# A change to a kernel

A Trainium2 kernel in raw Bass. Each change is traced through the code before it is run; then its result is given, and at the end why.

## The inputs

From the reference program:

~~~python
D_MODEL = 1024
BATCH = 1
SEQ = 256
DEPTH = 1
FOX_HEADS = 8
FOX_HEAD_DIM = 64
FOX_WIDTH = FOX_HEADS * FOX_HEAD_DIM
RET_HEADS = 4
RET_HEAD_DIM = 128
RET_WIDTH = RET_HEADS * RET_HEAD_DIM
MIX_WIDTH = FOX_WIDTH + RET_WIDTH
D_FF = 4 * D_MODEL
Q_BLOCK = 128
RET_CHUNK = 128
ROPE_BASE = 10000.0
EPS = 1e-6
N_MOD = 6
IN_COLS = 4 * FOX_WIDTH + FOX_HEADS + 4 * RET_WIDTH
DEPTH_2 = 2
NSA_HEADS = 8
NSA_KV_GROUPS = 2
NSA_HPG = NSA_HEADS // NSA_KV_GROUPS
NSA_HEAD_DIM = 64
NSA_WIDTH = NSA_HEADS * NSA_HEAD_DIM
NSA_KV_WIDTH = NSA_KV_GROUPS * NSA_HEAD_DIM
NSA_N_KV = 6
CMP_BLOCK = 32
CMP_STRIDE = 16
SEL_BLOCK = 64
SEL_TOP_N = 16
WINDOW = 512
NSA_QBLOCK = 64
POOL_WINDOWS = (2, 4, 8, 16)
POOL_GROUPS = len(POOL_WINDOWS)
POOL_WIDTH = D_MODEL - NSA_WIDTH
POOL_GROUP_DIM = POOL_WIDTH // POOL_GROUPS
A_IN = NSA_WIDTH + NSA_N_KV * NSA_KV_WIDTH + 3 * NSA_HEADS + POOL_WIDTH
GLA_HEADS = 4
GLA_KEY_WIDTH = D_MODEL // 2
GLA_VAL_WIDTH = D_MODEL
GLA_GATE_RANK = 16
def setup_inputs(seed=0):
    out = dict(first_inputs(seed))
    for name, value in second_inputs(seed + 1).items():
        if name != "x":
            out[name + "_2"] = value
    return out
def setup_inputs(seed=0):
    import zlib
    import numpy as np
    out = dict(_drawn_inputs(seed))
    spreads = {}
    factors = {'q_norm_gain': 8.0,
     'k_norm_gain': 8.0,
     'fox_out_gain': 8.0,
     'ret_out_gain': 7.239,
     'a_cmp_pos_2': 7.672,
     'a_cmp_b1_2': 54.69,
     'c_gate_b_2': 5.543}
    for name, (base, spread) in spreads.items():
        noise = np.random.default_rng([zlib.crc32(name.encode()), seed]).standard_normal(out[name].shape)
        drawn = base * np.exp(spread * noise) if base else spread * noise
        out[name] = __import__('jax').numpy.asarray(drawn.astype(out[name].dtype))
    for name, factor in factors.items():
        out[name] = (out[name] * factor).astype(out[name].dtype)
    return out
~~~

## The kernel

This version passes the check below. Parts that the changes do not touch are left out, as marked.

~~~python
from contextlib import ExitStack
import concourse.bass as bass
from concourse import mybir
F32 = mybir.dt.float32
F32R = mybir.dt.float32r
BF16 = mybir.dt.bfloat16
ACT = mybir.ActivationFunctionType
ALU = mybir.AluOpType
AX = mybir.AxisListType.X
P = 128
D = 1024
S = 256
NT = S // P
KC = D // P
# ... lines 15 to 23 left out
BLK = 4
KPT = 2
FFB = 256
MLP_STEPS = FF // FFB
MLP_TILES = 4 * MLP_STEPS
# ... lines 29 to 32 left out
A_IN = [(512, 512), (0, 512), (1024, 280), (1304, 512)]
# ... lines 34 to 38 left out
T_AIN = T_MLP0 + MLP_TILES
T_AOUT = T_AIN + BLK * len(A_IN)
# ... lines 41 to 73 left out
def units(n):
    return 4 * (n - 1) - (4 if n > 4 else 0)
# ... lines 76 to 85 left out
NCMP = 15
HC = 8 * NCMP
# ... lines 88 to 112 left out
    decay = np.zeros((P, 4, S), np.float64)
# ... lines 114 to 118 left out
    bands = np.zeros((P, 4, 384), np.float64)
# ... lines 120 to 130 left out
def block_program(nc, dram, out):
    with ExitStack() as ctx:
        def sb(name, shape, dt=F32):
            return ctx.enter_context(nc.sbuf_tensor(name, shape, dt))
        def sem(name):
            return ctx.enter_context(nc.semaphore(name))
# ... lines 137 to 141 left out
        hT_hi, hT_lo = hT[:, :, 0, :], hT[:, :, 1, :]
        acc = sb("acc", [P, 6 * D])
        rows = sb("rows", [P, 2, D])
        proj = sb("proj", [P, NT, 3072])
        qT = sb("qT", [P, 2 * D])
        kT = sb("kT", [P, 2 * D])
        uhi = sb("uhi", [P, 2, 512], F32R)
        ulo = sb("ulo", [P, 2, 512], F32R)
        sc = sb("sc", [P, 2, 512])
# ... lines 151 to 157 stand in the diff
        identb = sb("identb", [P, P], BF16)
# ... lines 159 to 169 stand in the diff
        bfor = sb("bfor", [P, 8])
        junk = sb("junk", [P, 1])
# ... lines 172 to 174 left out
        bn = sb("bn", [P, NT, 16])
        nhalf = sb("nhalf", [P, 8])
# ... lines 177 to 183 stand in the diff
        dec = sb("dec", [P, 4, 4])
        PJ = ctx.enter_context(nc.psum_tensor("PJ", [P, 4, 512], F32))
        AT = ctx.enter_context(nc.psum_tensor("AT", [P, 4, 512], F32))
        ident = cst[:, C_ID:C_ID + P]
        raw_full = [sem(f"raw_full{i}") for i in range(RAW)]
        hi_done = sem("hi_done")
        raw_done = sem("raw_done")
        w_used = sem("w_used")
        half_done = sem("half_done")
        prod_done = sem("prod_done")
        bank_free = [sem("bank_free0"), sem("bank_free1")]
        ld_c, ld_cst, ld_row, ld_tab, ld_sel, ld_sm = [sem(n) for n in (
# ... lines 196 to 209 left out
        tr_done, hThi_done, hTlo_done = sem("tr_done"), sem("hThi_done"), sem("hTlo_done")
        wsm_hi_done, wsm_done = sem("wsm_hi_done"), sem("wsm_done")
        dseq, aseq = sem("dseq"), sem("aseq")
        gt_sig = sem("gt_sig")
        ffT_mm, ffT_done, ff_mm, ff_abs, ff_ln, ff_done, cum_mm, cum_done = [sem(n) for n in (
            "ffT_mm", "ffT_done", "ff_mm", "ff_abs", "ff_ln", "ff_done", "cum_mm", "cum_done")]
        qk_norm, hd_tr, hd_done = sem("qk_norm"), sem("hd_tr"), sem("hd_done")
        at_mm, at_max, at_exp, at_tr, at_trd, at_pv, at_out = [sem(n) for n in (
            "at_mm", "at_max", "at_exp", "at_tr", "at_trd", "at_pv", "at_out")]
        rope_done, rt_tr, rt_done, rs_mm, rp_done, rv_mm = [sem(n) for n in (
            "rope_done", "rt_tr", "rt_done", "rs_mm", "rp_done", "rv_mm")]
        x_upd = sem("x_upd")
        up_out, uhi_done, ulo_done, usq, up_mm, up_tr = [sem(n) for n in (
# ... lines 223 to 228 stand in the diff
        ct_tr, ct_done, cv_mm, pm_mm, pm_done, py_mm, pl_hi, pl_lo, at_w, on_hi, on_lo = [sem(n) for n in (
            "ct_tr", "ct_done", "cv_mm", "pm_mm", "pm_done", "py_mm", "pl_hi", "pl_lo", "at_w", "on_hi", "on_lo")]
        ld_mix, ld_nsm, ld_nsa, ld_gla = sem("ld_mix"), sem("ld_nsm"), sem("ld_nsa"), sem("ld_gla")
        aT_mm, aT_done, z_mm, z_abs, z_ln, loga_done, b_mm, eb_done, kz_done = [sem(n) for n in (
            "aT_mm", "aT_done", "z_mm", "z_abs", "z_ln", "loga_done", "b_mm", "eb_done",
            "kz_done")]
        g_tr, g_trd, ga_mm, ga_done, up_st, st_done, go_mm = [sem(n) for n in (
            "g_tr", "g_trd", "ga_mm", "ga_done", "up_st", "st_done", "go_mm")]
        stored = sem("stored")
        def bank(pb, t):
            if pb == 2:
                return AT[:, 2 + t, :]
            return PJ[:, 2 * (1 - pb if pb < 2 else pb % 2) + t, :]
        B_IN, B_OUT = 0, 8
        B_MLP0, B_AIN = 10, 12
        B_AOUT, B_MLP1, B_CIN = 16, 18, 20
# ... lines 245 to 247 left out
        RQ, RK = RG, FK
        VCB, PCT, CSB = 1816, 2328, 2584
# ... lines 250 to 258 stand in the diff
        NF = len(GRP)
        up_banks = lambda j: slice(0, 2) if j % 2 else slice(2, 4)
# ... lines 261 to 263 left out
        def rows_of(t):
            return slice(t * P, (t + 1) * P)
# ... lines 266 to 269 left out
        u4 = lambda a: a[:, :, :].rearrange("p a (b s) -> p (a b) s", b=2)
# ... lines 271 to 369 left out
        def _(pool):
# ... lines 371 to 376 left out
            def bcast(dst, src):
                return pool.dma_start(dst, src.unsqueeze(0).broadcast_to([P, src.shape[0]]))
# ... lines 379 to 386 left out
            nc.gpsimd.memset(kT[64:P, :], 0.0).then_inc(acc_zero, 1)
            pool.wait_ge(h0_lo, KC)
            pool.wait_ge(acc_zero, 4)
            nc.gpsimd.memset(qT[64:P, :], 0.0).then_inc(acc_zero, 1)
            pool.wait_ge(acc_zero, 5)
            pool.dma_start(qT[64:72, :], dram["sel_c"]).then_inc(ld_sel, 16)
            pool.dma_start(kT[96:104, :], dram["sel_c"]).then_inc(ld_sel, 16)
            for c in (S_FQ, S_FK):
                rsqrt(c, 8)
                rsqrt(c + 8, 8)
# ... lines 397 to 410 stand in the diff
                bcast(rows[:, 1, :], dram[b][n // 2]).then_inc(ld_row, 16)
            load_ln(0)
            rsqrt(S_N2, 1)
# ... lines 414 to 423 stand in the diff
            pool.dma_start(acc[:, KPOS:KPOS + 32].rearrange("p (i m) -> p i m", i=2),
# ... lines 425 to 430 left out
            pool.wait_ge(pl_lo, 4)
            pool.wait_ge(on_lo, 2)
            bcast(acc[:, GB:GB + 512], dram["c_gate_b_2"][0]).then_inc(ld_gla, 16)
            bcast(acc[:, NG:NG + 256], dram["c_norm_g_2"][0]).then_inc(ld_gla, 16)
# ... lines 435 to 456 left out
        def _(act):
            order = [0]
            def link(ins):
                order[0] += 1
                ins.then_inc(aseq, 1)
                act.wait_ge(aseq, order[0])
# ... lines 463 to 581 left out
            act.dma_start(bfor[:, :], dram["b_forget"].broadcast_to([P, 8])).then_inc(ld_sm, 16)
# ... lines 583 to 590 left out
            act.wait_ge(ld_sm, 64)
            nc.scalar.activation(qkgain[:, 2:3], qkgain[:, 0:1], ACT.Copy, scale=0.125).then_inc(cast_done, 1)
# ... lines 593 to 599 stand in the diff
                nc.scalar.activation(lf[:, 3, :], lf[:, 2, :], ACT.Ln, bias=1.0).then_inc(ff_ln, 1)
            def head_squares(b):
                act.wait_ge(w_used, T_IN + 10 + b)
                for t in range(NT):
                    if b > 0:
                        act.wait_ge(sc_free, 2 * (b - 1) + t + 1)
                    nc.scalar.activation(sc[:, t, :], bank(b, t), ACT.Square).then_inc(sq_done, 1)
            def minus_cum():
                act.wait_ge(cum_mm, 1)
                act.wait_ge(acc_zero, 4)
                nc.scalar.activation(kT[64:72, :].rearrange("r (h s) -> r h s", h=8),
                                     AT[64:72, 1, 0:S].unsqueeze(1).broadcast_to([8, 8, S]), ACT.Copy,
                                     scale=-1.0).then_inc(cum_done, 1)
            def probs_out(n):
                act.wait_ge(at_tr, n + 1)
                if n >= 2:
                    act.wait_ge(at_pv, n - 1)
                nc.scalar.activation(prT[:, n % 2, :], AT[:, 2, :], ACT.Copy).then_inc(at_trd, 1)
            def heads_out(f):
# ... lines 619 to 625 left out
                nc.scalar.activation(dst[:, 4 * j:4 * j + 4, rows_of(t)],
                                     AT[0:64, 2 + f % 2, :].rearrange("d (h s) -> d h s", h=4), ACT.Copy,
                                     scale=gain).then_inc(hd_done, 1)
            def block_out(pb, s_end, col, n=512, scale=1.0):
                act.wait_ge(w_used, s_end)
                for t in range(NT):
                    nc.scalar.activation(proj[:, t, col:col + n], bank(pb, t)[:, 0:n], ACT.Copy, scale=scale)\
                        .then_inc(bank_free[pb % 2], 1)
            def exps(n):
                br, t, heads = GROUPS[n]
                act.wait_ge(at_max, n + 1)
                if n >= 2:
                    act.wait_ge(at_tr, n - 1)
                w = 512 // len(heads)
                for u, h in enumerate(heads):
                    ins = nc.scalar.activation(pr[:, n % 2, u * w:(u + 1) * w], AT[:, S_BANK[n], u * w:(u + 1) * w],
                                               ACT.Exp, bias=nmax[:, n % 2, u:u + 1],
                                               accum_out=rsum[:, t, 8 * br + h:8 * br + h + 1])
                ins.then_inc(at_exp, 1)
# ... lines 645 to 711 left out
            mod_row_out(5)
            hi_to(T_AIN + 1)
# ... lines 714 to 719 stand in the diff
                    nc.scalar.activation(
# ... lines 721 to 727 stand in the diff
                b = AT[0:n, 2 if f == 7 else 2 + f % 2, :]
                nc.scalar.activation(dst, b if len(dst.shape) == 2 else b.rearrange("d (h s) -> d h s", h=4),
# ... lines 730 to 739 stand in the diff
                ins.then_inc(c_z, 1)
            def gelu_exp():
                act.wait_ge(c_e, 1)
                nc.scalar.activation(gel[:, 3, :], gel[:, 2, :], ACT.Exp, scale=-GELU_C).then_inc(c_gel, 1)
            def branch_gates():
                act.wait_ge(bank_free[0], 2 * ((B_AIN + 2) // 2) + 2)
                nc.scalar.activation(proj[:, :, N_GT:N_GT + 24], proj[:, :, N_GT:N_GT + 24], ACT.Exp,
                                     scale=-1.0).then_inc(gate_exp, 1)
            def cmp_exp():
                act.wait_ge(cs_sub, 1)
                nc.scalar.activation(proj[:, 0, CSB:CSB + 240], proj[:, 0, CSB:CSB + 240], ACT.Exp).then_inc(cs_exp, 1)
            def cmp_out():
                act.wait_ge(ct_tr, 1)
                nc.scalar.activation(proj[0:HC, 0, PCT:PCT + S], AT[0:HC, 0, 0:S], ACT.Copy).then_inc(ct_done, 1)
            def u_out():
                act.wait_ge(w_used, T_AIN + 16)
                for t in range(NT):
                    nc.scalar.activation(proj[:, t, N_U:N_U + 512], bank(B_AIN + 3, t), ACT.Copy).then_inc(bank_free[1], 1)
            def means_out():
                for k in range(2):
                    act.wait_ge(pm_mm, k + 1)
                    nc.scalar.activation(proj[:, 1, RT_ + 512 * k:RT_ + 512 * (k + 1)], PJ[:, k, :],
                                         ACT.Copy).then_inc(pm_done, 1)
# ... lines 763 to 769 stand in the diff
                act.wait_ge(cv_mm, 1)
                act.wait_ge(w_used, T_AOUT)
                nc.scalar.activation(hT_hi[:, 0:4, rows_of(t)], AT[:, NSA_O[t], :].rearrange("p (c s) -> p c s", c=4),
                                     ACT.Copy).then_inc(on_hi, 1)
# ... lines 774 to 787 stand in the diff
            tiles(T_AOUT, T_AOUT + 4, {
                0: [lambda: exps(14)], 1: [lambda: exps(15)], 2: [lambda: exps(16)],
# ... lines 790 to 862 left out
        def _(dve):
            order = [0]
            def link(ins):
                order[0] += 1
                ins.then_inc(dseq, 1)
                dve.wait_ge(dseq, order[0])
# ... lines 869 to 1070 left out
            def maxima(n):
                u = len(GROUPS[n][2])
                dve.wait_ge(at_mm, n + 1)
                if n >= 2:
                    dve.wait_ge(at_exp, n - 1)
                nc.vector.tensor_reduce(nmax[:, n % 2, 0:u], AT[:, S_BANK[n], :].rearrange("p (u k) -> p u k", u=u),
                                        AX, ALU.max, negate=True).then_inc(at_max, 1)
            def probs_out(n):
                dve.wait_ge(at_tr, n + 1)
                if n >= 2:
                    dve.wait_ge(at_pv, n - 1)
                nc.vector.tensor_copy(prT[:, n % 2, :], AT[:, 2, :]).then_inc(at_trd, 1)
# ... lines 1083 to 1094 left out
                variance(col, n, width)
            def fox_final(t):
# ... lines 1097 to 1109 stand in the diff
                    cos = cst[:, C_COS + P * t:C_COS + P * (t + 1)].unsqueeze(1).broadcast_to([P, 4, P])
                    sin = cst[:, C_SIN + P * t:C_SIN + P * (t + 1)].unsqueeze(1).broadcast_to([P, 4, P])
# ... lines 1112 to 1116 left out
                    ins.then_inc(bank_free[b % 2], 1)
                    dve.wait_ge(bank_free[b % 2], 2 * (b // 2) + t + 1)
# ... lines 1119 to 1128 stand in the diff
                    variance(S_RO + 4 * t, 4, P)
                dve.wait_ge(hd_tr, 8)
# ... lines 1131 to 1193 left out
            for t in range(NT):
                for h in range(2):
                    add_gated(B_MLP0, t, h, (T_AIN, T_AIN), mod(5)).then_inc(src_ready, 1)
                for j in range(2):
                    quarter_lo(3, 2 * t + j)
# ... lines 1199 to 1205 stand in the diff
                        own = slice(64 * a, 64 * a + 64)
                        src = kT[own, i * 512:(i + 1) * 512].rearrange("d (g c j) -> d j g c", g=2, j=16)
                        dst = acc[own, KB + 480 * i:KB + 480 * (i + 1)].rearrange("d (b m g c) -> d b m g c", b=2, m=8, g=2)
                        for b in range(2):
                            pos = acc[own, KPOS + 16 * i + 8 * b:KPOS + 16 * i + 8 * b + 8]
# ... lines 1211 to 1216 stand in the diff
                link(ts(gel[:, 1, :], gel[:, 1, :], 0.044715, 1.0, ALU.mult, ALU.add))
                tt(gel[:, 2, :], gel[:, 1, :], gel[:, 0, :], ALU.mult).then_inc(c_e, 1)
            def gelu_end():
# ... lines 1220 to 1223 left out
                nc.vector.tensor_copy(proj[0:64, 1, GVR:GVR + HC].rearrange("e (g a c) -> e g a c", g=2, a=4),
                                      gel[:, 5, 30:60].rearrange("e (g c) -> e g c", g=2).unsqueeze(2).broadcast_to(
# ... lines 1226 to 1232 stand in the diff
            gate_of = proj[:, :, N_GT:N_GT + 24].rearrange("p t (h b) -> p t h b", b=3)
            def gates_out():
# ... lines 1235 to 1239 left out
            cs = csf.rearrange("p (t h c) -> p t h c", t=NT, h=8)
            csr = csf.rearrange("p (r c) -> p r c", c=NCMP)
            m01 = cst[:, C_M01:C_M01 + 30].rearrange("p (t c) -> p t c", t=NT).unsqueeze(2).broadcast_to([P, NT, 8, NCMP])
# ... lines 1243 to 1249 stand in the diff
            def cmp_probs():
                dve.wait_ge(cs_exp, 1)
# ... lines 1252 to 1257 left out
                tt(csr, csr, wide(cred[:, 2, :], NCMP), ALU.mult).then_inc(cs_p, 1)
            def weigh(n):
                br, t, heads = GROUPS[n]
                dve.wait_ge(at_exp, n + 1)
                h = slice(8 * br + heads[0], 8 * br + heads[-1] + 1)
                v = rinv[:, t, h]
                link(ts(v, rsum[:, t, h], 1e-30, None, ALU.max))
                link(nc.vector.reciprocal(v, v))
                link(tt(v, v, gate_of[:, t, heads[0]:heads[-1] + 1, 1 + br], ALU.mult))
                p_ = pr[:, n % 2, :].rearrange("p (u k) -> p u k", u=len(heads))
                tt(p_, p_, wide(v, 512 // len(heads)), ALU.mult).then_inc(at_w, 1)
            def nsa_lo(t):
                dve.wait_ge(on_hi, t + 1)
                tt(hT_lo[:, 0:4, rows_of(t)], AT[:, NSA_O[t], :].rearrange("p (c s) -> p c s", c=4),
                   hT_hi[:, 0:4, rows_of(t)].bitcast(F32), ALU.subtract).then_inc(on_lo, 1)
# ... lines 1273 to 1286 stand in the diff
            }, range(12, 15))
            tiles(T_AOUT, T_AOUT + 4, {
# ... lines 1289 to 1399 left out
        def _(pe):
# ... lines 1401 to 1419 left out
            def tile_part(o, s, t, hi, lo, k0, n=512, start=False, stop=False):
                for kk in range(KPT):
                    w = slice(512 * kk, 512 * kk + n)
                    ins = three(o[:, 0:n], hi[:, k0 + kk, rows_of(t)], lo[:, k0 + kk, rows_of(t)], whi[:, s % SPL, w],
                                wlo[:, s % SPL, w], start and kk == 0, stop and kk == KPT - 1)
                return ins
# ... lines 1426 to 1436 left out
            def first_block(pb, s0, stage, turn1):
                for t in range(NT):
# ... lines 1439 to 1443 left out
                    for i in range(BLK):
                        if i % 2 == 0:
                            pe.wait_ge(hTlo_done, units(stage) + 2 * t + i // 2 + 1)
                        if t == 0:
                            pe.wait_ge(raw_done, raw_of(s0 + i) + 1)
# ... lines 1449 to 1461 stand in the diff
                s = s0 + 4 + q
# ... lines 1463 to 1465 left out
                if t == NT - 1:
                    ins.then_inc(w_used, 1)
# ... lines 1468 to 1476 left out
            def small(n, done):
                for k in range(KC):
                    mm(AT[0:2 * n, 0, 0:S], wsm2[:, k, 0:2 * n], hT_hi[:, k, :], start=k == 0, stop=False,
                       skip_group_check=True)
                    ins = mm(AT[0:n, 0, 0:S], wsm2[:, k, 0:n], hT_lo[:, k, :], start=False, stop=k == KC - 1,
                             skip_group_check=True)
# ... lines 1483 to 1490 left out
            def mlp(m, s0, pb, stage, src, early=None, spare=None):
# ... lines 1492 to 1573 left out
                for t in range(NT):
# ... lines 1575 to 1578 left out
                    for j, f, h in parts:
# ... lines 1580 to 1590 left out
                        elif t == NT - 1 and h == 1:
                            ins.then_inc(w_used, 1)
                        elif t == NT - 1 and last:
                            ins.then_inc(half_done, 1)
            def softmax_scores(n):
                br, t, heads = GROUPS[n]
                fox = n < NF
# ... lines 1598 to 1600 left out
                kw = P * (t + 1)
                n_heads = len(heads)
# ... lines 1603 to 1613 stand in the diff
                if n == 0:
                    pe.wait_ge(hd_done, 8)
                if n >= NF:
                    pe.wait_ge(at_w, n - NF + 1)
# ... lines 1618 to 1806 left out
                mod_bcast(5, 2)
            mlp(0, T_MLP0, B_MLP0, 2, from_q, quarters(3, from_x, (0, 1)), gate_f_row)
# ... lines 1809 to 1829 stand in the diff
                    pe.wait_ge(kb_done, i + 1)
                    for m in range(16):
                        ins = mm(AT[0:64, 0, 32 * i:32 * i + 30], acc[:, 1024 * i + 64 * m:1024 * i + 64 * (m + 1)],
                                 acc[:, KB + 480 * i + 30 * m:KB + 480 * i + 30 * (m + 1)], start=m == 0, stop=m == 15)
# ... lines 1834 to 1850 stand in the diff
                for t in range(NT):
                    ins = nc.tensor.transpose(AT[0:HC, 0, t * P:(t + 1) * P], proj[:, 0, CSB + HC * t:CSB + HC * (t + 1)],
# ... lines 1853 to 1858 left out
            def cmp_values():
                pe.wait_ge(ct_done, 1)
                for t in range(NT):
                    for c in range(4):
                        ins = mm(AT[:, NSA_O[t], c * P:(c + 1) * P], proj[0:HC, 0, VCB + c * P:VCB + (c + 1) * P],
                                 proj[0:HC, 0, PCT + t * P:PCT + (t + 1) * P], start=started(t, {0, 1}), stop=False,
                                 skip_group_check=True)
# ... lines 1866 to 1876 stand in the diff
                pe.wait_ge(at_trd, n + 1)
# ... lines 1878 to 1882 left out
                for e in range(2):
# ... lines 1884 to 1887 left out
                    else:
                        for kt in range(NT):
                            ins = mm(o[:, c0:c0 + P], proj[:, kt, v0:v0 + 64],
                                     prT[:, n % 2, (2 * e + kt) * P:(2 * e + kt + 1) * P], start=started(t, {e}),
                                     stop=br == 1 and kt == 1, skip_group_check=True)
                ins.then_inc(at_pv, 1)
# ... lines 1894 to 1905 stand in the diff
                pe.wait_ge(pm_done, 2)
# ... lines 1907 to 1911 left out
            S_, T_, V_ = nsa_scores, nsa_probs, nsa_values
            between = {
                4: [lambda: nsa_transposes(0), lambda: nsa_transposes(1)], 5: [lambda: nsa_transposes(2)],
                7: [compress], 8: [lambda: nsa_transposes(3), lambda: nsa_transposes(4)],
                9: [lambda: nsa_transposes(5), lambda: nsa_transposes(6), compress2],
# ... lines 1917 to 1923 stand in the diff
            }
            mixer(B_AIN, T_AIN, 3, quarters(3, from_x, (2, 3), [(mod_row, 8)]), [n for _, n in A_IN], between)
            between = {0: [lambda: V_(11), lambda: T_(12), lambda: S_(14)],
                       1: [lambda: V_(12), lambda: T_(13), lambda: S_(15)],
                       2: [lambda: V_(13), lambda: T_(14), lambda: S_(16)],
                       3: [lambda: V_(14), lambda: T_(15), lambda: S_(17)]}
# ... lines 1930 to 1936 stand in the diff
            out_tile(B_AOUT, T_AOUT, 0, 0, 0)
            V_(15)
# ... lines 1939 to 2037 left out
def kernel(**inputs):
# ... lines 2039 to 2043 left out
    arrays, dram = {}, {}
    for name, a in list(((n, inputs[n]) for n in _INS)) + list(constants().items()):
        a = _np.ascontiguousarray(a)
        arrays[f"in_{name}_dram"] = a
        dram[name] = nc.dram_tensor(f"in_{name}_dram", a.shape, _mybir.dt.from_np(a.dtype), kind="ExternalInput").ap()
# ... lines 2049 to 2052 left out
~~~

## The check

Each version is built for the chip and then run in the instruction-level simulator with its race detector on. The run must end, and the outputs must be finite and agree with the reference within bounds. A version can fail by a data race, a semaphore race, a deadlock, NaN or inf, wrong values, a read of memory that it has not written, or a refusal by the build. The simulator fills memory that was never written with NaN and refuses most reads of bytes that still belong to an earlier tile.

## Change 1, to the kernel above

~~~diff
--- before.py
+++ after.py
@@ -151,7 +151,7 @@
         pr = sb("pr", [P, 2, 512])
         prT = sb("prT", [P, 2, 512])
         cst = sb("cst", [P, C_SBUF])
-        tab = sb("tab", [P, 1536])
+        kst = sb("kst", [P, 4, 512], F32R)
         blocks4 = lambda a: a.rearrange("p (b s) -> p b s", b=4)
         u_slot = lambda j: (blocks4(uhi[:, j % 2, :]), blocks4(ulo[:, j % 2, :])) if j < MLP_STEPS - 1 else \
             (hT_hi[:, 0:4, P:], hT_lo[:, 0:4, P:])
@@ -159,11 +159,11 @@
         negb = sb("negb", [P, P], BF16)
         wsm = sb("wsm", [P, KC, 16])
         wsm2 = sb("wsm2", [P, KC, 32], F32R)
-        lfT = sb("lfT", [16, S])
+        lfT = rows[0:16, 1, 0:S]
         cvec = sb("cvec", [P, 4, KC])
         pscale = sb("pscale", [P, 4])
         fgain = acc[:, 0:512]
-        rgain = tab[:, 1024:1536]
+        decay, rgain, bands = kT[:, 0:1024], kT[:, 1024:1536], qT[:, 0:1536]
         modc = sb("modc", [P, 4 * BLK])
         xT = qT[:, :].rearrange("p (k s) -> p k s", k=KC)
         qkgain = sb("qkgain", [64, 3])
@@ -177,7 +177,8 @@
         nmax = sb("nmax", [P, 2, 4])
         rsum = sb("rsum", [P, NT, 16])
         rinv = sb("rinv", [P, NT, 16])
-        nsm = sb("nsm", [64, 194])
+        nsm = sb("nsm", [64, 258])
+        kcst = sb("kcst", [P, 2, 2, 16], F32R)
         gel = sc[0:64, 0, 0:360].rearrange("p (a b) -> p a b", a=6)
         cred = sb("cred", [P, 4, 16])
         aT = sc[0:32, 1, 0:S]
@@ -223,6 +224,7 @@
             "up_out", "uhi_done", "ulo_done", "usq", "up_mm", "up_tr")]
         cross_out = sem("cross_out")
         gate_exp = sem("gate_exp")
+        nt_lo, kc_hi = sem("nt_lo"), sem("kc_hi")
         nt_tr, nt_done, kb_done, c_mm, c_z, c_e, c_gel, c2_mm, c2_done, cs_mm, cs_sub, cs_exp, cs_p = [sem(n) for n in (
             "nt_tr", "nt_done", "kb_done", "c_mm", "c_z", "c_e", "c_gel", "c2_mm", "c2_done", "cs_mm", "cs_sub",
             "cs_exp", "cs_p")]
@@ -250,9 +252,13 @@
         RT_, GVR = 1816, 2840
         N_U = 1304
         N_GT = 1280
-        KB, KPOS, POOLW, KDUP = 2048, 3008, 5056, 1304
+        KB, KPOS, POOLW, KDUP = 2048, 3008, 5632, 1304
+        QD, KD = 3040, 5088
+        K_HI = (2, 0)
         LOGA, ST, GB, NG, GW2 = 0, 1024, 4096, 4608, 4864
         S_N1, S_FQ, S_FK, S_FO, S_RO, S_N2, S_LN, S_GO = 0, 2, 18, 34, 50, 58, 62, 70
+        q_stack = lambda h: (uhi, ulo)[h // 4][:, :, :].rearrange("p a s -> p (a s)")[:, S * (h % 4):S * (h % 4 + 1)]
+        q_tile = lambda j, t: (uhi, ulo)[j][:, :, :].rearrange("p a (b s) -> p (a b) s", b=2)[:, :, t * P:(t + 1) * P]
         GRP = [(0, [0, 1, 2, 3]), (0, [4, 5, 6, 7]), (1, [0, 1]), (1, [2, 3]), (1, [4, 5]), (1, [6, 7])]
         HEAD_ORDER = [0, 1, 4, 5, 2, 3, 6, 7]
         GROUPS = [(br, t, heads) for br in (0, 0, 1) for t, heads in GRP]
@@ -397,14 +403,14 @@
             pool.wait_ge(mod_mm, 4)
             pool.dma_start(cst[:, C_MIX:], dram["const_c"][:, C_MIX:C_SBUF]).then_inc(ld_mix, 16)
             bcast(fgain, dram["fox_out_gain"].rearrange("a h d -> (a h d)")).then_inc(ld_mix, 16)
-            bcast(rgain, dram["ret_out_gain"].rearrange("a h d -> (a h d)")).then_inc(ld_mix, 16)
-            pool.dma_start(tab[:, 0:1024], dram["decay_c"]).then_inc(ld_mix, 16)
             for t in range(NT):
                 rsqrt(S_FO + 8 * t, 8)
+            pool.wait_ge(at_mm, NF)
+            pool.dma_start(decay, dram["decay_c"]).then_inc(ld_tab, 16)
+            bcast(rgain, dram["ret_out_gain"].rearrange("a h d -> (a h d)")).then_inc(ld_tab, 16)
             for t in range(NT):
                 rsqrt(S_RO + 4 * t, 4)
             pool.wait_ge(src_ready, units(2))
-            pool.dma_start(tab[:, :], dram["bands_c"]).then_inc(ld_tab, 16)
             def load_ln(n):
                 g, b = (("ln1_g_2", "ln1_b_2"), ("ln2_g_2", "ln2_b_2"))[n % 2]
                 bcast(rows[:, 0, :], dram[g][n // 2]).then_inc(ld_row, 16)
@@ -414,10 +420,13 @@
             rsqrt(S_N2 + 1, 1)
             pool.dma_start(nsm[:, 64:66], dram["a_cmp_b1_2"][0].rearrange("i e -> e i"),
                            allow_slow_non_contiguous=True).then_inc(ld_nsm, 16)
-            pool.dma_start(nsm[:, 66:194].rearrange("e (i d) -> e i d", i=2),
-                           dram["a_cmp_w2_2"][0].rearrange("i e d -> e i d")).then_inc(ld_nsm, 16)
+            for c in range(2):
+                pool.dma_start(nsm[:, 66 + 64 * c:130 + 64 * c], dram["a_cmp_w2_2"][0][0]).then_inc(ld_nsm, 16)
+            pool.dma_start(nsm[:, 194:258], dram["a_cmp_w2_2"][0][1]).then_inc(ld_nsm, 16)
             pool.dma_start(pscale[:, :], dram["a_pool_scale_2"].rearrange("a (g d) -> d (a g)", d=P),
                            allow_slow_non_contiguous=True).then_inc(ld_nsm, 16)
+            pool.wait_ge(tr_done, units(3))
+            pool.dma_start(bands, dram["bands_c"]).then_inc(ld_tab, 16)
             pool.wait_ge(src_ready, units(4))
             pool.dma_start(acc[:, 0:KB].rearrange("p (i m e) -> p i m e", i=2, m=16),
                            dram["a_cmp_w1_2"][0].rearrange("i (m p) e -> p i m e", p=P)).then_inc(ld_nsa, 16)
@@ -593,7 +602,7 @@
             nc.scalar.activation(wsm2[:, :, 0:8], wsm[:, :, 0:8], ACT.Copy).then_inc(wsm_hi_done, 1)
             def ff_turned():
                 act.wait_ge(ffT_mm, 1)
-                nc.scalar.activation(lfT[:, :], AT[0:16, 0, 0:S], ACT.Copy).then_inc(ffT_done, 1)
+                nc.scalar.activation(lfT, AT[0:16, 0, 0:S], ACT.Copy).then_inc(ffT_done, 1)
             def ff_logs():
                 act.wait_ge(ff_abs, 1)
                 link(nc.scalar.activation(lf[:, 2, :], lf[:, 1, :], ACT.Exp, scale=-1.0))
@@ -714,6 +723,22 @@
             for q in range(4):
                 quarter_hi(3, q)
                 hi_to(T_AIN + 3) if q == 1 else None
+            def keys_twice(src, t):
+                nc.scalar.activation(acc[:, KD + 256 * t:KD + 256 * (t + 1)].rearrange("p (g a d) -> p g a d", g=2, a=2),
+                                     src.rearrange("p (g d) -> p g d", g=2).unsqueeze(2).broadcast_to([P, 2, 2, 64]), ACT.Copy)
+            def queries_out():
+                act.wait_ge(w_used, T_AIN + 8)
+                for t in range(NT):
+                    nc.scalar.activation(
+                        acc[:, QD + D * t:QD + D * (t + 1)].rearrange("p (h a d) -> p h a d", h=8, a=2),
+                        bank(B_AIN + 1, t).rearrange("p (h d) -> p h d", h=8).unsqueeze(2).broadcast_to([P, 8, 2, 64]),
+                        ACT.Copy, scale=0.125).then_inc(bank_free[(B_AIN + 1) % 2], 1)
+            def window_out():
+                act.wait_ge(w_used, T_AIN + 12)
+                for t in range(NT):
+                    keys_twice(bank(B_AIN + 2, t)[:, 0:128], t)
+                    nc.scalar.activation(proj[:, t, 1152:1304], bank(B_AIN + 2, t)[:, 128:280], ACT.Copy)\
+                        .then_inc(bank_free[B_AIN % 2], 1)
             def keys_out():
                 act.wait_ge(w_used, T_AIN + 4)
                 for t in range(NT):
@@ -721,7 +746,8 @@
                         proj[:, t, KDUP:KDUP + 512].rearrange("p (c a d) -> p c a d", c=4, a=2),
                         bank(B_AIN, t)[:, 0:256].rearrange("p (c d) -> p c d", c=4).unsqueeze(2).broadcast_to([P, 4, 2, 64]),
                         ACT.Copy)
-                    nc.scalar.activation(proj[:, t, 768:1024], bank(B_AIN, t)[:, 256:512], ACT.Copy)\
+                    keys_twice(bank(B_AIN, t)[:, 256:384], t)
+                    nc.scalar.activation(proj[:, t, 896:1024], bank(B_AIN, t)[:, 384:512], ACT.Copy)\
                         .then_inc(bank_free[B_AIN % 2], 1)
             def nt_out(f, dst, n=64):
                 act.wait_ge(nt_tr, f + 1)
@@ -730,10 +756,10 @@
                                      ACT.Copy).then_inc(nt_done, 1)
             def q_out(f):
                 t, j = (f - 3) // 2, (f - 3) % 2
-                nt_out(f, qT[0:64, :].rearrange("d (h s) -> d h s", h=8)[:, 4 * j:4 * j + 4, rows_of(t)])
+                nt_out(f, q_tile(j, t), P)
             def hidden_bias():
                 act.wait_ge(c_mm, 1)
-                act.wait_ge(ld_nsm, 48)
+                act.wait_ge(ld_nsm, 80)
                 for i in range(2):
                     ins = nc.scalar.activation(gel[:, 0, 30 * i:30 * i + 30], AT[0:64, 0, 32 * i:32 * i + 30], ACT.Identity,
                                                bias=nsm[:, 64 + i:65 + i])
@@ -763,7 +789,7 @@
             def pooled_hi():
                 for g in range(4):
                     act.wait_ge(py_mm, g // 2 + 1)
-                    nc.scalar.activation(u4(uhi)[:, g, :], PJ[:, 2 + g // 2, (g % 2) * S:(g % 2 + 1) * S], ACT.Copy,
+                    nc.scalar.activation(hT_hi[:, 4 + g, :], PJ[:, 2 + g // 2, (g % 2) * S:(g % 2 + 1) * S], ACT.Copy,
                                          scale=pscale[:, g:g + 1]).then_inc(pl_hi, 1)
             def nsa_hi(t):
                 act.wait_ge(at_pv, PV_DONE[1][t])
@@ -774,14 +800,14 @@
             tiles(T_AIN, T_AOUT, {
                 3: [keys_out],
                 4: [lambda f=f: nt_out(f, kT[:, f * 512:(f + 1) * 512], P) for f in range(2)],
-                5: [lambda: nt_out(2, kT[0:64, 1024:1536])],
-                7: [lambda: block_out(B_AIN + 1, T_AIN + 8, 0, scale=0.125), hidden_bias],
+                5: [lambda: nt_out(2, kst[:, K_HI[0], :], P)],
+                7: [queries_out, hidden_bias],
                 8: [gelu_exp] + [lambda f=f: q_out(f) for f in (3, 4)],
                 9: [lambda f=f: q_out(f) for f in (5, 6)],
                 10: [lambda: exps(6)],
-                11: [lambda: block_out(B_AIN + 2, T_AIN + 12, 1024, 280), branch_gates, lambda: exps(7)],
+                11: [window_out, branch_gates, lambda: exps(7)],
                 12: [lambda: exps(8)],
-                13: [cmp_exp, lambda: nt_out(7, kT[0:64, 1536:2048]), lambda: exps(9)],
+                13: [cmp_exp, lambda: nt_out(7, kst[:, K_HI[1], :], P), lambda: exps(9)],
                 14: [cmp_out, lambda: exps(10)],
                 15: [u_out, lambda: exps(11), means_out, lambda: exps(12), pooled_hi, lambda: exps(13)],
             }, range(12, 15))
@@ -1097,13 +1123,13 @@
                 rstd_wait()
                 o = proj[:, t, FQ:FQ + 512]
                 link(tt(heads8(o), heads8(o), wide(rstd[:, S_FO + 8 * t:S_FO + 8 * t + 8], 64), ALU.mult))
-                dve.wait_ge(ld_mix, 64)
+                dve.wait_ge(ld_mix, 32)
                 link(tt(o, o, fgain, ALU.mult))
                 dve.wait_ge(bank_free[0], 4)
                 tt(o, o, proj[:, t, OG:OG + 512], ALU.mult).then_inc(src_ready, 1)
             def rotate(b, dst, k):
                 dve.wait_ge(w_used, T_IN + BLK * (b + 1))
-                dve.wait_ge(ld_mix, 64)
+                dve.wait_ge(ld_mix, 32)
                 dve.wait_ge(hd_tr, 8)
                 for t in range(NT):
                     xh = bank(b, t).rearrange("p (h d) -> p h d", h=4)
@@ -1119,10 +1145,11 @@
                     link(tt(proj[:, t, dst:dst + 512], sc[:, 0, :], sc[:, 1, :], ALU.add))
                     dve.nop().then_inc(rope_done, 1)
             def decayed(h):
+                dve.wait_ge(ld_tab, 32) if h == 0 else None
                 dve.wait_ge(rs_mm, h + 1)
                 p_ = (pr, prT)[h // 2][:, h % 2, :]
-                tt(p_[:, 0:S], AT[:, h % 2, 0:S], tab[:, S * h:S * (h + 1)], ALU.mult)
-                tt(p_[:, S:S + P], AT[:, h % 2, S:S + P], tab[:, S * h:S * h + P], ALU.mult).then_inc(rp_done, 1)
+                tt(p_[:, 0:S], AT[:, h % 2, 0:S], decay[:, S * h:S * (h + 1)], ALU.mult)
+                tt(p_[:, S:S + P], AT[:, h % 2, S:S + P], decay[:, S * h:S * h + P], ALU.mult).then_inc(rp_done, 1)
             def ret_norm():
                 for t in range(NT):
                     dve.wait_ge(sq_done, 8 + t + 1)
@@ -1199,7 +1226,7 @@
                 lo_to(T_AIN + 3)
             def block_keys():
                 dve.wait_ge(ld_nsa, 48)
-                dve.wait_ge(ld_nsm, 48)
+                dve.wait_ge(ld_nsm, 80)
                 for i in range(2):
                     dve.wait_ge(nt_done, i + 1)
                     for a in range(2):
@@ -1211,6 +1238,15 @@
                             ins = tt(dst[:, b], src[:, a::2, :, b:b + NCMP],
                                      pos.unsqueeze(2).unsqueeze(3).broadcast_to([64, 8, 2, NCMP]), ALU.add)
                     ins.then_inc(kb_done, 1)
+            def q_low(f):
+                t, j = (f - 3) // 2, (f - 3) % 2
+                dve.wait_ge(nt_done, f + 1)
+                own = q_tile(j, t)[64:P]
+                tt(own, AT[64:P, 2 + f % 2, :].rearrange("d (h s) -> d h s", h=4), own.bitcast(F32), ALU.subtract)\
+                    .then_inc(nt_lo, 1)
+            def k_low(f, br):
+                dve.wait_ge(nt_done, f + 1)
+                tt(kst[:, K_HI[br] + 1, :], AT[:, 2, :], kst[:, K_HI[br], :].bitcast(F32), ALU.subtract).then_inc(nt_lo, 1)
             def gelu_start():
                 dve.wait_ge(c_z, 1)
                 link(tt(gel[:, 1, :], gel[:, 0, :], gel[:, 0, :], ALU.mult))
@@ -1226,7 +1262,12 @@
                                           [64, 2, 4, NCMP])).then_inc(c_gel, 1)
             def compressed_out():
                 dve.wait_ge(c2_mm, 1)
-                nc.vector.tensor_copy(gel[:, 0, 0:30], AT[0:64, 0, 64:94]).then_inc(c2_done, 1)
+                kc = AT[:, 0, 64:94].rearrange("p (g c) -> p g c", g=2)
+                nc.vector.tensor_copy(kcst[:, :, :, NCMP:16], nhalf[:, 0:4].rearrange("p (a g c) -> p a g c", a=2, g=2))\
+                    .then_inc(c2_done, 1)
+                nc.vector.tensor_copy(kcst[:, 0, :, 0:NCMP], kc).then_inc(kc_hi, 1)
+                dve.wait_ge(kc_hi, 1)
+                tt(kcst[:, 1, :, 0:NCMP], kc, kcst[:, 0, :, 0:NCMP].bitcast(F32), ALU.subtract).then_inc(c2_done, 1)
                 tt(proj[0:HC, 0, VCB:VCB + 512].rearrange("r (h d) -> r h d", h=8),
                    AT[0:HC, 0, 96:160].unsqueeze(1).broadcast_to([HC, 8, 64]),
                    cst[0:HC, C_HM:C_HM + 8].unsqueeze(2).broadcast_to([HC, 8, 64]), ALU.mult).then_inc(c2_done, 1)
@@ -1243,7 +1284,7 @@
             mng = cst[:, C_MNG:C_MNG + 30].rearrange("p (t c) -> p t c", t=NT).unsqueeze(2).broadcast_to([P, NT, 8, NCMP])
             def cmp_max():
                 dve.wait_ge(cs_mm, 2)
-                link(tt(cs, AT[:, 0, 256:496].rearrange("p (t h c) -> p t h c", t=NT, h=8), m01, ALU.mult))
+                link(tt(cs, AT[:, 0, 256:512].rearrange("p (t h c) -> p t h c", t=NT, h=8)[:, :, :, 0:NCMP], m01, ALU.mult))
                 link(tt(cs, cs, mng, ALU.add))
                 link(nc.vector.tensor_reduce(cred[:, 0, :], csr, AX, ALU.max))
                 tt(csr, csr, wide(cred[:, 0, :], NCMP), ALU.subtract).then_inc(cs_sub, 1)
@@ -1273,14 +1314,15 @@
             def pooled_lo():
                 for g in range(4):
                     dve.wait_ge(pl_hi, 2 * (g // 2) + 2)
-                    stt(u4(ulo)[:, g, :], PJ[:, 2 + g // 2, (g % 2) * S:(g % 2 + 1) * S], pscale[:, g:g + 1],
-                        u4(uhi)[:, g, :].bitcast(F32), ALU.mult, ALU.subtract).then_inc(pl_lo, 1)
+                    stt(hT_lo[:, 4 + g, :], PJ[:, 2 + g // 2, (g % 2) * S:(g % 2 + 1) * S], pscale[:, g:g + 1],
+                        hT_hi[:, 4 + g, :].bitcast(F32), ALU.mult, ALU.subtract).then_inc(pl_lo, 1)
             tiles(T_AIN, T_AOUT, {
-                5: [block_keys], 7: [gelu_start], 8: [gelu_end], 9: [compressed_out],
+                5: [block_keys, lambda: k_low(2, 0)], 7: [gelu_start], 8: [gelu_end, lambda: q_low(3), lambda: q_low(4)],
+                9: [compressed_out, lambda: q_low(5), lambda: q_low(6)],
                 10: [lambda: maxima(6)],
                 11: [gates_out, lambda: weigh(6), lambda: maxima(7)],
                 12: [lambda: maxima(8), lambda: probs_out(6), lambda: weigh(7), cmp_max],
-                13: [lambda: maxima(9), lambda: probs_out(7), cmp_probs, lambda: weigh(8)],
+                13: [lambda: k_low(7, 1), lambda: maxima(9), lambda: probs_out(7), cmp_probs, lambda: weigh(8)],
                 14: [lambda: maxima(10), lambda: probs_out(8), lambda: weigh(9)],
                 15: [lambda: maxima(11), lambda: probs_out(9), lambda: weigh(10), lambda: maxima(12), lambda: probs_out(10),
                      lambda: weigh(11), pooled_lo, lambda: maxima(13), lambda: probs_out(11), lambda: weigh(12)],
@@ -1449,13 +1491,14 @@
                         ins = tile_part(bank(pb, t), s0 + i, t, hT_hi, hT_lo, KPT * i, 512, i == 0, i == BLK - 1)
                         if t == NT - 1:
                             ins.then_inc(w_used, 1)
-            def out_first(pb, s0, q):
+            def out_first(pb, s0, q, hi=None, lo=None):
                 h, i = q // 2, q % 2
                 pe.wait_ge(raw_done, raw_of(s0 + q) + 1)
                 for t in range(NT):
                     if i == 0:
                         bank_wait(pb + h, t)
-                    ins = tile_part(bank(pb + h, t), s0 + q, t, u4(uhi), u4(ulo), KPT * i, start=i == 0)
+                    ins = tile_part(bank(pb + h, t), s0 + q, t, u4(uhi) if hi is None else hi, u4(ulo) if lo is None else lo, KPT * i,
+                                    start=i == 0)
                 ins.then_inc(w_used, 1)
             def out_tile(pb, s0, k0, t, q):
                 h, i = q // 2, q % 2
@@ -1603,11 +1646,16 @@
                 mm(AT[:, S_BANK[n], :].rearrange("p (u k) -> p u k", u=n_heads)[:, :, kw - P:kw], identb[:, :],
                    negb[:, :].unsqueeze(1).broadcast_to([P, n_heads, P]), start=True, stop=False, skip_group_check=True)
                 for u, h in enumerate(heads):
-                    rows = slice(0, 104) if fox else slice(0, 64)
-                    q = qT[rows, h * S + t * P:h * S + (t + 1) * P]
-                    k0 = h * S if fox else (1024, 1536)[br] + S * (h // 4)
+                    cols = slice(h * S + t * P, h * S + (t + 1) * P)
                     o = AT[:, S_BANK[n], u * kw:(u + 1) * kw]
-                    ins = mm(o, q, kT[rows, k0:k0 + kw], start=False, stop=True, skip_group_check=True)
+                    if fox:
+                        ins = mm(o, qT[0:104, cols], kT[0:104, h * S:h * S + kw], start=False, stop=True,
+                                 skip_group_check=True)
+                        continue
+                    for part in range(2):
+                        k0 = S * (h // 4)
+                        ins = mm(o, q_stack(h)[:, rows_of(t)], kst[:, K_HI[br] + part, k0:k0 + kw], start=False, stop=part == 1,
+                                 skip_group_check=True)
                 ins.then_inc(at_mm, 1)
             def prob_transposes(n):
                 pe.wait_ge(at_exp, n + 1)
@@ -1809,21 +1857,23 @@
             def nsa_transposes(f):
                 if f < 3:
                     pe.wait_ge(bank_free[0], 2 * (B_AIN // 2) + 2)
-                    srcs = [proj[:, t, 512 + P * f + 64 * g:512 + P * f + 64 * (g + 1)] for g in range(2) for t in range(NT)]
+                    srcs = [acc[:, KD + 256 * t + P * g:KD + 256 * t + P * (g + 1)] for g in range(2) for t in range(NT)]
                     if f < 2:
                         srcs = [proj[:, t, KDUP + P * (2 * f + g):KDUP + P * (2 * f + g + 1)] for g in range(2) for t in range(NT)]
                 elif f < 7:
                     t, j = (f - 3) // 2, (f - 3) % 2
                     pe.wait_ge(bank_free[1], 2 * ((B_AIN + 1) // 2) + 2)
-                    srcs = [proj[:, t, 64 * (4 * j + a):64 * (4 * j + a + 1)] for a in range(4)]
+                    srcs = [acc[:, QD + D * t + P * (4 * j + a):QD + D * t + P * (4 * j + a + 1)] for a in range(4)]
                 else:
                     pe.wait_ge(bank_free[0], 2 * ((B_AIN + 2) // 2) + 2)
                     pe.wait_ge(at_trd, NF + 1)
-                    srcs = [proj[:, t, 1024 + 64 * g:1024 + 64 * (g + 1)] for g in range(2) for t in range(NT)]
+                    srcs = [acc[:, KD + 256 * t + P * g:KD + 256 * t + P * (g + 1)] for g in range(2) for t in range(NT)]
                 if 2 <= f < 7:
                     pe.wait_ge(nt_done, f - 1)
+                if 4 <= f < 7:
+                    pe.wait_ge(nt_lo, f - 3 if f > 4 else 1)
                 for c, a in enumerate(srcs):
-                    ins = nc.tensor.transpose(AT[0:P if f < 2 else 64, 2 if f == 7 else 2 + f % 2, c * P:(c + 1) * P], a, ident)
+                    ins = nc.tensor.transpose(AT[:, 2 if f == 7 else 2 + f % 2, c * P:(c + 1) * P], a, ident)
                 ins.then_inc(nt_tr, 1)
             def compress():
                 for i in range(2):
@@ -1834,17 +1884,18 @@
                 ins.then_inc(c_mm, 1)
             def compress2():
                 pe.wait_ge(c_gel, 2)
-                mm(AT[0:64, 0, 64:94], nsm[:, 66:130], gel[:, 5, 0:30], start=True, stop=True)
-                mm(AT[0:HC, 0, 96:160], proj[0:64, 1, GVR:GVR + HC], nsm[:, 130:194], start=True, stop=True)\
+                mm(AT[:, 0, 64:94], nsm[:, 66:194], gel[:, 5, 0:30], start=True, stop=True)
+                mm(AT[0:HC, 0, 96:160], proj[0:64, 1, GVR:GVR + HC], nsm[:, 194:258], start=True, stop=True)\
                     .then_inc(c2_mm, 1)
             def cmp_scores(tiles):
-                pe.wait_ge(c2_done, 2)
-                pe.wait_ge(nt_done, 7)
+                pe.wait_ge(c2_done, 3)
+                pe.wait_ge(nt_lo, 5)
                 for t in tiles:
                     for h in range(8):
-                        ins = mm(AT[:, 0, 256 + HC * t + NCMP * h:256 + HC * t + NCMP * (h + 1)],
-                                 qT[0:64, h * S + t * P:h * S + (t + 1) * P],
-                                 gel[:, 0, NCMP * (h // 4):NCMP * (h // 4 + 1)], start=True, stop=True)
+                        for part in range(2):
+                            ins = mm(AT[:, 0, 256 + P * t + 16 * h:256 + P * t + 16 * (h + 1)],
+                                     q_stack(h)[:, rows_of(t)],
+                                     kcst[:, part, h // 4, :], start=part == 0, stop=part == 1)
                 ins.then_inc(cs_mm, 1)
             def cmp_transposes():
                 pe.wait_ge(cs_p, 1)
@@ -1866,11 +1917,13 @@
                 ins.then_inc(cv_mm, 1)
             def nsa_scores(n):
                 if n == NF:
-                    pe.wait_ge(nt_done, 7)
+                    pe.wait_ge(nt_lo, 5)
+                if n == NF + 6:
+                    pe.wait_ge(nt_lo, 6)
                 softmax_scores(n)
             def nsa_probs(n):
                 if n == NF + 1:
-                    pe.wait_ge(nt_done, 8)
+                    pe.wait_ge(nt_lo, 6)
                 prob_transposes(n)
             def nsa_values(n):
                 br, t, heads = GROUPS[n]
@@ -1894,12 +1947,12 @@
             def pool_bands():
                 pe.wait_ge(bank_free[0], 2 * ((B_AIN + 2) // 2) + 2)
                 pe.wait_ge(bank_free[1], 2 * ((B_AIN + 3) // 2) + 2)
-                pe.wait_ge(ld_tab, 16)
+                pe.wait_ge(ld_tab, 48)
                 for g in range(4):
                     o = PJ[:, g // 2, (g % 2) * S:(g % 2 + 1) * S]
                     u = lambda t: proj[:, t, N_U + P * g:N_U + P * (g + 1)]
-                    mm(o, u(0), tab[:, 384 * g:384 * g + S], start=True, stop=False)
-                    ins = mm(o[:, P:S], u(1), tab[:, 384 * g + S:384 * (g + 1)], start=False, stop=True)
+                    mm(o, u(0), bands[:, 384 * g:384 * g + S], start=True, stop=False)
+                    ins = mm(o[:, P:S], u(1), bands[:, 384 * g + S:384 * (g + 1)], start=False, stop=True)
                     if g % 2:
                         ins.then_inc(pm_mm, 1)
             def pool_mix():
@@ -1917,7 +1970,7 @@
                 10: [lambda: S_(6)],
                 11: [lambda: S_(7), lambda: cmp_scores((0,))],
                 12: [lambda: T_(6), lambda: S_(8), lambda: cmp_scores((1,))],
-                13: [lambda: V_(6), lambda: nsa_transposes(7), lambda: T_(7), lambda: S_(9)],
+                13: [lambda: V_(6), lambda: nsa_transposes(7), lambda: S_(9), lambda: T_(7)],
                 14: [lambda: V_(7), cmp_transposes, lambda: T_(8), lambda: S_(10)],
                 15: [cmp_values, lambda: V_(8), lambda: T_(9), lambda: S_(11), pool_bands, lambda: V_(9), lambda: T_(10), lambda: S_(12),
                      pool_mix, lambda: V_(10), lambda: T_(11), lambda: S_(13)],
@@ -1930,7 +1983,7 @@
             for q in range(4):
                 if q == 0:
                     pe.wait_ge(pl_lo, 4)
-                out_first(B_AOUT, T_AOUT, q)
+                out_first(B_AOUT, T_AOUT, q, hT_hi[:, 4:8, :], hT_lo[:, 4:8, :])
                 for step in between[q]:
                     step()
             pe.wait_ge(on_lo, 1)
~~~

### Trace

1. Hunks in order.
- `tab` (6144 B) becomes `kst` [P,4,512] F32R (8192 B).
- `lfT` moves to `rows[0:16,1,0:S]`. `decay` and `rgain` move into kT columns 0:1536, `bands` into qT columns 0:1536.
- `nsm` grows to 258 columns; `kcst` [P,2,2,16] is new; `nt_lo` and `kc_hi` are new semaphores.
- acc map: QD 3040, KD 5088, POOLW 5632. q stacks live in uhi/ulo.
- Pool: ld_mix drops to two DMAs, ld_tab carries three, ld_nsm carries five.
- ACT: queries and two key sets are duplicated into acc; q and k transposes use 128 partitions; pooled goes to hT chunks 4..7.
- DVE: `decayed` gains a ld_tab wait, `q_low` and `k_low` are added, `compressed_out` and `cmp_max` are recast.
- PE: scores run in hi/lo parts, the waits are renumbered, S_(9) moves before T_(7), and `out_first` takes hT.

2. Space. Growth is 2048 - 1024 + 256 + 256 = 1536 B per partition. Other tensors are left out, so no total can be formed.

3. acc layout. QD covers 3040 to 3040 + 2*1024 = 5088; KD covers 5088 to 5600; POOLW is 5632, and 512 columns end at 6144 = 6*D. KPOS ends at 3040. Nothing overlaps. KD lies partly on `mod(5)`, which `add_gated` reads. `keys_out` waits `w_used` T_AIN+4, whose matmuls contract all eight chunks of hT, made from the finished x. Those reads are over.

4. KD is written twice. PE transpose 2 reads it, and `window_out` overwrites it at ACT step 11. ACT passed `nt_tr` 3 in `nt_out(2)` at step 5, so the transpose had completed. Later loads at GB, NG and GW2 wait for `pl_lo` 4, behind transposes 3 to 7 on PE.

5. Layout of the stacks. `queries_out` writes (h a d), 128 columns per head with both halves equal. Transposing `QD + D*t + P*(4j+a)` puts q on partitions 0:64 and again on 64:128. `q_tile(j,t)` maps head 4j+a to column 256a + 128t, and `q_stack(h)` reads S*(h%4) in the same buffer. Keys land at g*256 + t*128, matching `k0 = S*(h//4)`. With duplicated khi and klo, the two parts give (qhi+qlo)·khi + (qhi+qlo)·klo, the full product.

6. Is `own` subtracted before its hi copy lands? `q_low` waits `nt_done` f+1 and touches only partitions 64:128. Both inputs start at partition 64, one in PSUM and one in SBUF, so one PSUM input is used. Legal.

7. nt_lo counts: k_low(2)=1, q_low(3..6)=2..5, k_low(7)=6. Bank 2+f%2:
- f=4 reuses bank 2 after f=2: waits nt_done 3 and nt_lo 1.
- f=5 reuses bank 3 after f=3: nt_done 4, nt_lo 2.
- f=6 reuses bank 2 after f=4: nt_done 5, nt_lo 3.
- f=3 reuses bank 3 after f=1, which has no low part: nt_done 2.
S_(6) waits nt_lo 5, and T_(6) follows it. f=7 waits `at_trd` 7, covering T_(6). ACT and DVE never read one bank together, since DVE waits for nt_done and the next fill waits for nt_lo.

8. Does the move in slot 13 race on bank 2 or hang? After transpose 7, T_(7) waits `nt_lo` 6. ACT 13 runs cmp_exp, nt_out(7), exps(9); DVE 13 runs k_low(7), maxima(9), then probs_out(7). PE issues S_(9) first, then T_(7), the order DVE expects. T_(7) needs `at_w` 2 from weigh(7) in DVE 12. There is no cycle on the printed lines. S_(9)'s bank wait is left out, as is S_BANK.

9. Steps 8 and 9. DVE 8 does q_low(3), q_low(4) after gelu_end; PE 9 needs nt_lo 2 and 3 for transposes 5 and 6, then compress2. DVE compressed_out waits c2_mm 1 before q_low(5), and that PE work needs neither q_low(5) nor q_low(6). It advances.

10. Compressed keys. nsm 66:194 is w2[0] twice, so AT[:,0,64:94] has kc on both halves; w2[1] sits at 194:258. kcst column 15 is filled from nhalf for both parts and groups, so no unwritten byte feeds the matmul. The low part waits `kc_hi` 1. c2_done totals 3, and `cmp_scores` waits 3. Scores use 256 + 128t + 16h, ending at 512 inside the bank; `cmp_max` slices 0:15. Each two-part group is contiguous in PE order, so a later `start` clears only bits of finished groups.

11. ld_nsm is 16 + 32 + 16 + 16 = 80, and both printed waits say 80. ld_mix is 32, with two waits changed; others, if any, are left out. ld_tab 32 covers decay and rgain. Could the bands DMA satisfy that wait early? It is issued after `tr_done` 8, past the stage fed by the retention output that `decayed` helps form, so the wait is long met. PE waits 48.

12. decay into kT: Pool waits `at_mm` NF = 6, the last fox score, so PE has finished kT. It stands after the S_FO rsqrt calls; were `decayed(0)` issued on DVE ahead of fox variance, a cycle would arise. That order is left out, as is where the retention transposes are stored. rgain is dead before nt_out(0..2) overwrites kT.

13. bands into qT: issued after `tr_done` 8, when the stage 2 transposes are done. Stage 3 uses `from_x`, and q_out no longer writes qT, so nothing printed rewrites it before `pool_bands`. Other readers of xT are left out.

14. uhi and ulo are now live until S_(17). Pooled output had to leave, and goes to hT chunks 4..7. `pooled_hi` follows `u_out`, which waited `w_used` T_AIN+16, so all A_IN reads of hT are over. `out_first` indexes hT_hi[:,4:8] by KPT*i, matching chunks 4+g, behind `pl_lo` 4. nsa_hi touches only chunks 0:4. q_out overwrites MLP slots after PE finished them, since nt_tr comes later on PE.

15. lfT in rows: load_ln comes after `src_ready` 4, past the forget path. Earlier users of rows slot 1 are left out, so no printed line shows a clash.

16. Weighing. No printed line yields a fault. The riskiest new access is T_(7) overwriting AT bank 2 while `k_low(7, 1)` reads it, closed by `pe.wait_ge(nt_lo, 6)`. Residual risk lies in the reuse of kT, qT and rows against unseen lines, and in space. The forecast is a pass.

Verdict before the run: it passes the check (chance of passing: 71 in 100).

### Result

The version passed the check. It also gave the right result on a Trainium2 chip.

## Why change 1 passed

A near version read memory that it had not written, or went out of bounds:

~~~text
RuntimeError: Attempt to read data for sbuf tensor kst (id: 22) accessed memory that's uninitialized
~~~

From that version to this one:

~~~diff
--- before.py
+++ after.py
@@ -1323,5 +1323,5 @@
                 11: [gates_out, lambda: weigh(6), lambda: maxima(7)],
                 12: [lambda: maxima(8), lambda: probs_out(6), lambda: weigh(7), cmp_max],
-                13: [lambda: maxima(9), lambda: k_low(7, 1), lambda: probs_out(7), cmp_probs, lambda: weigh(8)],
+                13: [lambda: k_low(7, 1), lambda: maxima(9), lambda: probs_out(7), cmp_probs, lambda: weigh(8)],
                 14: [lambda: maxima(10), lambda: probs_out(8), lambda: weigh(9)],
                 15: [lambda: maxima(11), lambda: probs_out(9), lambda: weigh(10), lambda: maxima(12), lambda: probs_out(10),
@@ -1655,5 +1655,5 @@
                     for part in range(2):
                         k0 = S * (h // 4)
-                        ins = mm(o, q_stack(h)[:, rows_of(t)], kst[:, K_HI[br - 1] + part, k0:k0 + kw], start=False, stop=part == 1,
+                        ins = mm(o, q_stack(h)[:, rows_of(t)], kst[:, K_HI[br] + part, k0:k0 + kw], start=False, stop=part == 1,
                                  skip_group_check=True)
                 ins.then_inc(at_mm, 1)
@@ -1971,5 +1971,5 @@
                 11: [lambda: S_(7), lambda: cmp_scores((0,))],
                 12: [lambda: T_(6), lambda: S_(8), lambda: cmp_scores((1,))],
-                13: [lambda: V_(6), lambda: nsa_transposes(7), lambda: T_(7), lambda: S_(9)],
+                13: [lambda: V_(6), lambda: nsa_transposes(7), lambda: S_(9), lambda: T_(7)],
                 14: [lambda: V_(7), cmp_transposes, lambda: T_(8), lambda: S_(10)],
                 15: [cmp_values, lambda: V_(8), lambda: T_(9), lambda: S_(11), pool_bands, lambda: V_(9), lambda: T_(10), lambda: S_(12),
~~~

The easiest place to break was which `kst` slots a score group reads. `K_HI = (2, 0)`, and `nt_out(2)` and `k_low(2, 0)` fill slots 2 and 3 before `S_(6)`, which waits `nt_lo` 5. Slots 0 and 1 are filled only by `nt_out(7)` and `k_low(7, 1)` in slot 13. Groups 6 to 11 have `br` 0, so `K_HI[br] + part` reads 2 and 3. Groups 12 to 17 read 0 and 1, behind `pe.wait_ge(nt_lo, 6)` at `n == NF + 6`.

The near version used `K_HI[br - 1]`. For `br` 0 that is `K_HI[-1]` = 0, so `S_(6)` in slot 10 would read slots 0 and 1 before any write. The message names `kst` as uninitialized; the exact instruction is likely, not named. The rule that refuses the read is the checker's.

The two reorderings matter separately. In the near order `T_(7)` waits `nt_lo` 6 before `S_(9)`, while DVE runs `maxima(9)`, which waits `at_mm` 10, before `k_low(7, 1)`. By the code that is a cycle, masked by the earlier read error and not run. This version puts `k_low(7, 1)` first and `S_(9)` before `T_(7)`; either order alone breaks that cycle.

The trace in hindsight. The forecast was right. Steps 7 and 8 carried it: they recounted `nt_lo` and walked slot 13, the order that avoids the near version's hidden cycle. No step checked `K_HI[br]` against the slots written before `S_(6)`, the point the near run exposed; step 5 checked the partition halves and the columns, not the slot.

Step 12 is false in "rgain is dead before nt_out(0..2) overwrites kT": only `nt_out` 0 and 1 write kT, columns 0:1024, and `nt_out(2)` now writes `kst`; rgain at 1024:1536 is not overwritten by them.

Space, S_BANK, the place of `decayed(0)`, the GW2 load and earlier users of `rows` rested on left-out lines. The pass settles them for this version as built and simulated, and the chip result was right.

To carry over. When one buffer holds several operand sets filled at different times, evaluate the slot index for every branch value, negative tuple indices included, against the fills completed before the first read. When a wait is added to a PE step, check that the DVE step meeting it does not sit behind a wait on later PE work.
